# A change to a kernel

A Trainium2 kernel in Tile for eight cores. Each change is traced through the code before it is run; then its result is given, and at the end why.

## The inputs

From the reference program:

~~~python
D_MODEL = 1024
BATCH = 1
SEQ = 1024
DEPTH = 1
HEAD_DIM = 64
CONV_CH = 256
CONV_WIDTH = 31
N_Q_HEADS = 12
N_KV_HEADS = 4
Q_PER_KV = N_Q_HEADS // N_KV_HEADS
NSA_WIDTH = N_Q_HEADS * HEAD_DIM
MIX_WIDTH = CONV_CH + NSA_WIDTH
KV_WIDTH = N_KV_HEADS * HEAD_DIM
CMP_LEN = 32
CMP_STRIDE = 16
CMP_HIDDEN = 256
SEL_BLOCK = 64
SEL_TOPK = 8
WINDOW = 512
Q_BLOCK = 64
N_BRANCH = 3
FORCED_BONUS = 1000.0
D_FF = -(-8 * D_MODEL // (3 * 256)) * 256
IN_COLS = 2 * CONV_CH + NSA_WIDTH + 6 * KV_WIDTH + N_BRANCH * N_Q_HEADS
EPS = 1e-6
kernel_name = "hymba_conformer_nsa_alibi_trunk"
_drawn_inputs = setup_float32
def setup_float32(seed: int = 0) -> dict:
    key = jax.random.key(0)
    ks = jax.random.split(key, 20)
    f32 = jnp.float32
    def nrm(k, shape, scale):
        return jax.random.normal(k, shape, f32) * scale
    return {
        "x": nrm(ks[0], (BATCH, SEQ, D_MODEL), 1.0),
        "attn_norm": 1.0 + nrm(ks[1], (DEPTH, D_MODEL), 0.05),
        "w_in": nrm(ks[2], (DEPTH, D_MODEL, IN_COLS), D_MODEL ** -0.5),
        "conv_w": nrm(ks[3], (DEPTH, CONV_WIDTH, CONV_CH), CONV_WIDTH ** -0.5),
        "conv_b": nrm(ks[4], (DEPTH, CONV_CH), 0.01),
        "conv_ln_g": 1.0 + nrm(ks[5], (DEPTH, CONV_CH), 0.05),
        "conv_ln_b": nrm(ks[6], (DEPTH, CONV_CH), 0.01),
        "cmp_k_pe": nrm(ks[7], (DEPTH, CMP_LEN, HEAD_DIM), 0.1),
        "cmp_k_w1": nrm(ks[8], (DEPTH, CMP_LEN, HEAD_DIM, CMP_HIDDEN), (CMP_LEN * HEAD_DIM) ** -0.5),
        "cmp_k_w2": nrm(ks[9], (DEPTH, CMP_HIDDEN, HEAD_DIM), CMP_HIDDEN ** -0.5),
        "cmp_v_pe": nrm(ks[10], (DEPTH, CMP_LEN, HEAD_DIM), 0.1),
        "cmp_v_w1": nrm(ks[11], (DEPTH, CMP_LEN, HEAD_DIM, CMP_HIDDEN), (CMP_LEN * HEAD_DIM) ** -0.5),
        "cmp_v_w2": nrm(ks[12], (DEPTH, CMP_HIDDEN, HEAD_DIM), CMP_HIDDEN ** -0.5),
        "w_out": nrm(ks[13], (DEPTH, MIX_WIDTH, D_MODEL), MIX_WIDTH ** -0.5),
        "ffn_norm": 1.0 + nrm(ks[14], (DEPTH, D_MODEL), 0.05),
        "w_gate_up": nrm(ks[15], (DEPTH, D_MODEL, 2 * D_FF), D_MODEL ** -0.5),
        "w_down": nrm(ks[16], (DEPTH, D_FF, D_MODEL), D_FF ** -0.5),
        "final_norm": 1.0 + nrm(ks[17], (D_MODEL,), 0.05),
    }
def setup_float32(seed=0):
    import zlib
    import numpy as np
    out = dict(_drawn_inputs(seed))
    spreads = {}
    factors = {'conv_b': 8.0,
     'conv_ln_g': 2.922,
     'conv_ln_b': 21.595,
     'cmp_k_pe': 38.743,
     'cmp_v_pe': 2.899}
    for name, (base, spread) in spreads.items():
        noise = np.random.default_rng([zlib.crc32(name.encode()), seed]).standard_normal(out[name].shape)
        drawn = base * np.exp(spread * noise) if base else spread * noise
        out[name] = jnp.asarray(drawn.astype(out[name].dtype))
    for name, factor in factors.items():
        out[name] = (out[name] * factor).astype(out[name].dtype)
    return out
def setup_inputs():
    return {k: jnp.asarray(v).astype(jnp.bfloat16) for k, v in setup_float32(0).items()}
~~~

## The kernel

This version passes the check below.

~~~python
import math
import numpy as np
import ml_dtypes
from concourse import mybir
import concourse.bass as bass
from concourse.libnrt import PhysicalAddress, get_dma_mask_from_physical, logical_to_physical_core_id
A = mybir.AluOpType
AF = mybir.ActivationFunctionType
AX = mybir.AxisListType
BF = mybir.dt.bfloat16
F32 = mybir.dt.float32
P = 128
D = 1024
DFF = 2816
NEG = -1e30
G8 = [list(range(8))]
NHC = 22
NCH = 11
def input_shard_spec():
    return {}
def _slopes():
    def p2(m):
        s = 2.0 ** (-8.0 / m)
        return [s ** (i + 1) for i in range(m)]
    return np.asarray(p2(8) + p2(16)[0::2][:4], dtype=np.float32)
def _bf(a):
    return np.ascontiguousarray(np.asarray(a, dtype=np.float32).astype(ml_dtypes.bfloat16))
def _tables():
    sl = _slopes().reshape(4, 3)
    hi = sl.astype(ml_dtypes.bfloat16).astype(np.float32)
    lo = sl - hi
    tq = np.zeros((4, 16, 4, 3, 128), np.float32)
    for r, v in enumerate((hi, lo, hi, lo)):
        tq[:, r] = v[:, None, :, None]
    tq[:, 4] = 1.0
    tk = np.zeros((2, 64, 8, 2, 128), np.float32)
    j = np.arange(128)
    for h in range(2):
        for a in range(8):
            kt = a - 1 + h
            if kt >= 0:
                for b in range(2):
                    tk[h, 2 * kt + b, a, :, b * 64:(b + 1) * 64] = 1.0
            else:
                tk[h, 20, a] = NEG
            tk[h, 16, a] = 128.0 * kt
            tk[h, 17, a] = 128.0 * kt
            tk[h, 18, a] = j
            tk[h, 19, a] = j
    tk = tk[:, :22]
    tkc = np.zeros((64, 64), np.float32)
    tkc[16] = 16.0 * np.arange(64)
    tkc[17] = tkc[16]
    tkc[20, 63] = NEG
    q = np.arange(128)[:, None]
    k = np.arange(128)[None, :]
    caus = np.where(k <= q, 0.0, NEG)
    edge = np.where(k > q, 0.0, NEG)
    t128 = np.zeros((128, 128 + 256 + 256), np.float32)
    t128[:, :128] = np.eye(128)
    t128[:, 128:256] = caus
    t128[:, 256:384] = edge
    t128[:, 384:512] = caus.T
    t128[:, 512:] = edge.T
    th = np.zeros((2, 128, 4 * 64 + 2 * 16), np.float32)
    n = np.arange(64)[None, :]
    jb = np.arange(16)[None, :]
    for h in range(2):
        for i in range(4):
            t = 128 * (h + 2 * i) + np.arange(128)[:, None]
            th[h, :, i * 64:(i + 1) * 64] = np.where((16 * n + 31 <= t) & (n < 63), 0.0, NEG)
            if i >= 2:
                cur = t // 64
                f = np.where((jb == 0) | (jb == cur) | (jb == cur - 1), 1000.0, 0.0)
                f = np.where(jb <= cur, f, NEG)
                th[h, :, 256 + (i - 2) * 16:256 + (i - 1) * 16] = f
    hm = np.ones((8, 32, 1), np.float32)
    hm[0] = 0.0
    return dict(tq=_bf(tq.reshape(4, 16, 1536)), tk=_bf(tk.reshape(2, 22, 2048)), tkc=_bf(tkc),
                t128=_bf(t128), th=_bf(th), hm=hm)
def kernel(tc, ins, outs):
    nc = tc.nc
    out = outs[0]
    T = {k: nc.inline_tensor(v, name="tbl_" + k) for k, v in _tables().items()}
    V, S, PE, SY, GP = nc.vector, nc.scalar, nc.tensor, nc.sync, nc.gpsimd
    a_pid = S.partition_id()
    a_half = a_pid % 2
    v_pid = V.partition_id()
    v_half = v_pid % 2
    x2d = ins["x"][0]
    win = ins["w_in"][0]
    from contextlib import ExitStack
    es = ExitStack()
    with es:
        cst = es.enter_context(tc.sbuf_pool(name="cst", bufs=1))
        ps = es.enter_context(tc.psum_pool(name="ps", bufs=1))
        def s1(shape, dt=F32):
            return ps.tile(shape, dt, name="s1", tag="s1", bufs=2, padded_shape=None)
        def s2(shape, dt=F32):
            return ps.tile(shape, dt, name="s2", tag="s2", bufs=2)
        def cv(shape, dt=F32):
            return ps.tile(shape, dt, name="cv", tag="cv", bufs=1)
        def trp(shape, dt=BF):
            return ps.tile(shape, dt, name="trp", tag="trp", bufs=2)
        def unit(tag, n, name, dt=BF):
            return cst.tile([P, n], dt, name=name, tag=tag)
        def G(i, name):
            return unit(f"G{i}", 4096, name)[:]
        wout = cst.tile([P, 8, 1024], BF, name="wout", tag="wout")
        kaug = cst.tile([P, 8, 2, 128], BF, name="kaug")
        vaug = [cst.tile([P, 8, 65], BF, name=f"vaug{b}") for b in range(2)]
        qa = [cst.tile([P, 4, 3, 128], BF, name=f"qa{b}") for b in range(2)]
        kcaug = cst.tile([P, 64], BF, name="kcaug")
        vc = cst.tile([64, 64], BF, name="vc")
        gates = cst.tile([P, 4, 9], F32, name="gates")
        t128 = cst.tile([P, 640], BF, name="t128")
        th = cst.tile([P, 288], BF, name="th")
        ident = t128[:, 0:128]
        mQ = t128[:, 128:384].rearrange("p (m k) -> p m k", m=2)
        mT = t128[:, 384:640].rearrange("p (m k) -> p m k", m=2)
        xo = cst.tile([P, D], BF, name="xo")
        cola = cst.tile([8, 128], BF, name="cola")
        colsrc = cst.tile([106, 128], BF, name="colsrc")
        gan = cst.tile([P, 8], F32, name="gan")
        cols = cst.tile([P, 106], F32, name="cols")
        mixT = cst.tile([P, 8, 128], BF, name="mixT")
        gfin = cst.tile([P, D], BF, name="gfin")
        hT = cst.tile([P, 8, 160], BF, name="hT")
        hm = cst.tile([32, 1], F32, name="hm")
        cb = cst.tile([1, 256], BF, name="cb")
        onesr = cst.tile([1, 128], BF, name="onesr")
        w2 = cst.tile([P, 2, 2, 64], BF, name="w2")
        rC = cst.tile([P, 2, 8, 64], BF, name="rC")
        sC = unit("rO", 1536, "sC")[:, 0:1024].rearrange("p (s k u) -> p s k u", s=8, k=2)
        def v3(ap, a):
            return ap.rearrange("p (a f) -> p a f", a=a)
        wB = v3(G(0, "wB"), 8)
        def cut(lo, hi, c0, c1):
            return win[lo * 128:hi * 128, c0:c1].rearrange("(k p) f -> p k f", p=P)
        S.dma_start(out=xo[:], in_=x2d[bass.ds(a_pid * 128, 128), :])
        S.dma_start(out=t128[:, 0:128], in_=T["t128"][:, 0:128])
        S.dma_start(out=cola[:], in_=ins["attn_norm"][0].rearrange("(a b) -> a b", b=128))
        for kk in range(2):
            SY.dma_start(out=wB[:, kk * 4:kk * 4 + 4, 0:256], in_=cut(kk * 4, kk * 4 + 4, 1792, 2048))
            SY.dma_start(out=wB[:, kk * 4:kk * 4 + 4, 256:512], in_=cut(kk * 4, kk * 4 + 4, 2304, 2560))
        sy_pid = SY.partition_id()
        sy_half = sy_pid % 2
        sy_g = (sy_pid >> 1).with_bounds(min_val=0, max_val=3)
        wV = v3(G(1, "wV"), 8)
        wA = v3(G(2, "wA"), 8)
        w1 = [G(3 + i, f"w1{i}").rearrange("p (j f) -> p j f", j=16) for i in range(2)]
        wC = v3(G(7, "wC"), 8)
        diag = [G(8 + i, f"diag{i}")[:, 0:31 * 128].rearrange("p (k f) -> p k f", k=31) for i in range(2)]
        wQ = v3(unit("D0", 6144, "wQ")[:], 8)
        sQ = unit("D1", 6144, "sQ")[0:64, 0:3072].rearrange("p (s r u) -> p s r u", s=8, r=3)
        rQ = unit("D2", 6144, "rQ")[0:64, 0:3072].rearrange("p (s r u) -> p s r u", s=8, r=3)
        xhh = G(10, "xhh")
        xw = [xhh[:, 1040:2064].rearrange("p (k f) -> p k f", k=2), xhh[:, 0:1040].rearrange("p (k f) -> p k f", k=2)]
        sV = xhh[:, 2064:3160].rearrange("p (s f) -> p s f", s=8)
        dsc = unit("D3", 2048, "accpcs", F32)
        rV = dsc[:, 768:1536].bitcast(BF)[:, 0:1233].rearrange("p (s f) -> p s f", s=9)
        xh, hh = xhh[0:32, 0:1024], xhh[0:32, 1024:2048]
        wg = cst.tile([P, 8, 36], BF, name="wg")
        p1 = tc.sbuf_pool(name="p1", bufs=1)
        p1p = p1.__enter__()
        ss = cst.tile([P, 2], F32, name="ss")
        zt = cst.tile([P, 128], BF, name="zt")
        V.memset(zt[:], 0.0)
        eps = cst.tile([P, 1], F32, name="eps")
        V.memset(eps[:], 1e-6)
        ones = cst.tile([P, 128], BF, name="ones")
        V.memset(ones[:], 1.0)
        scr = cst.tile([P, 2], F32, name="scr")
        S.activation(scr[:, 0:1], eps[:], AF.Sqrt)
        def warm(n, tl=None, after=None):
            if n:
                wp = tl([P, 4, 128]) if tl else ps.tile([P, 4, 128], F32, name="wp", tag="po", bufs=1)
                for _ in range(n):
                    w_ = PE.matmul(wp[:], zt[:], zt[:].unsqueeze(1).to_broadcast([P, 4, 128]), start=True, stop=True)
                    if after is not None:
                        dep(w_, after, "keep the array clocked while the exchange is under way")
        warm(13)
        GP.memset(ss[:, 1:2], 1.0)
        V.memset(kaug[64:128], 0.0)
        V.memset(kaug[96:98], 1.0)
        GP.memset(qa[0][64:128], 0.0)
        GP.memset(qa[1][64:128], 0.0)
        SY.dma_start(out=xh, in_=x2d[bass.ds((sy_pid * 128 + 992) % 1024, 32), :])
        SY.dma_start(out=hm[:], in_=T["hm"][bass.ds(sy_pid, 1)].rearrange("a p o -> (a p) o"))
        for kk in range(4):
            SY.dma_start(out=wQ[:, kk * 2:kk * 2 + 2], in_=cut(kk * 2, kk * 2 + 2, 512, 1280))
        SY.dma_start(out=kaug[64:86].rearrange("p a b c -> p (a b c)"),
                     in_=T["tk"][bass.ds(sy_half, 1)].rearrange("a p f -> (a p) f"))
        for b in (1, 0):
            SY.dma_start(out=qa[b][80:96].rearrange("p a b c -> p (a b c)"),
                         in_=T["tq"][bass.ds(sy_g, 1)].rearrange("a p f -> (a p) f"))
        gatedA = []
        for kk in range(4):
            gatedA.append(SY.dma_start(out=wA[:, kk * 2:kk * 2 + 2], in_=cut(kk * 2, kk * 2 + 2, 1280, 1792)))
        SY.dma_start(out=t128[:, 128:], in_=T["t128"][:, 128:])
        GP.dma_start(out=colsrc[44:106], in_=ins["conv_w"][0].rearrange("k (c f) -> (k c) f", f=128))
        GP.dma_start(out=colsrc[0:8], in_=ins["ffn_norm"][0].rearrange("(a b) -> a b", b=128))
        GP.dma_start(out=colsrc[8:10], in_=ins["conv_ln_g"][0].rearrange("(a b) -> a b", b=128))
        GP.dma_start(out=colsrc[10:12], in_=ins["conv_ln_b"][0].rearrange("(a b) -> a b", b=128))
        GP.dma_start(out=colsrc[12:28], in_=ins["cmp_k_pe"][0].rearrange("(a l) d -> a (l d)", l=2))
        GP.dma_start(out=colsrc[28:44], in_=ins["cmp_v_pe"][0].rearrange("(a l) d -> a (l d)", l=2))
        gatedV = []
        for kk in range(2):
            gatedV.append(SY.dma_start(out=wV[:, kk * 4:kk * 4 + 4, 0:256], in_=cut(kk * 4, kk * 4 + 4, 2048, 2304)))
            gatedV.append(SY.dma_start(out=wV[:, kk * 4:kk * 4 + 4, 256:512], in_=cut(kk * 4, kk * 4 + 4, 2560, 2816)))
        gatedV.append(SY.dma_start(out=wg[:], in_=cut(0, 8, 2816, 2852)))
        gated = []
        for i, nm in enumerate(("cmp_k_w1", "cmp_v_w1")):
            for kk in range(4):
                gated.append(SY.dma_start(out=w1[i][:, kk * 4:kk * 4 + 4],
                             in_=ins[nm][0][kk * 8:kk * 8 + 8].rearrange("(j two) d h -> (two d) j h", two=2)))
        for i, nm in enumerate(("cmp_k_w2", "cmp_v_w2")):
            SY.dma_start(out=w2[:, i], in_=ins[nm][0].rearrange("(t p) d -> p t d", p=P))
        SY.dma_start(out=th[:], in_=T["th"][bass.ds(sy_half, 1)].rearrange("a p f -> (a p) f"))
        SY.dma_start(out=kcaug[64:128], in_=T["tkc"][:, :])
        SY.dma_start(out=cb[:], in_=ins["conv_b"][:, :])
        gatedC = gated[4:]
        for kk in range(4):
            gatedC.append(SY.dma_start(out=wC[:, kk * 2:kk * 2 + 2], in_=cut(kk * 2, kk * 2 + 2, 0, 512)))
        later = []
        for kk in range(4):
            later.append(SY.dma_start(out=wout[:, 2 * kk:2 * kk + 2],
                                      in_=ins["w_out"][0][kk * 256:(kk + 1) * 256].rearrange("(k p) f -> p k f", p=P)))
        later.append(SY.dma_start(out=gfin[:], in_=ins["final_norm"][None, :].to_broadcast([P, D])))
        def dep(after, before, why):
            tc.add_manual_dep(after.ins, before.ins.name,
                              mybir.DependencyInfo(mybir.DependencyClass.Sync, mybir.DependencyReason.DATA), reason=why)
        for b in range(2):
            GP.memset(vaug[b][:, :, 64:65], 1.0)
        GP.memset(onesr[:], 1.0)
        GP.memset(vc[:], 0.0)
        GP.memset(kcaug[0:64], 0.0)
        I32 = mybir.dt.int32
        def rstd_newton(dst, var, n):
            w = cst.tile([P, 4], F32, name="nw", tag="nw", bufs=2)
            a_, t_ = w[0:n, 0:1], w[0:n, 1:2]
            V.tensor_scalar(a_, var, 1e-6, None, A.add)
            V.tensor_scalar(t_.bitcast(I32), a_.bitcast(I32), 1, None, A.logical_shift_right)
            V.tensor_scalar(dst.bitcast(I32), t_.bitcast(I32), -1, 0x5F3759DF, A.mult, A.add)
            for _ in range(3):
                V.tensor_tensor(t_, dst, dst, A.mult)
                V.tensor_tensor(t_, t_, a_, A.mult)
                V.tensor_scalar(t_, t_, -0.5, 1.5, A.mult, A.add)
                V.tensor_tensor(dst, dst, t_, A.mult)
        def rstd_of(dst, ss, n):
            S.activation(dst, ss, AF.Sqrt, scale=1.0 / D, bias=eps[0:n])
            V.reciprocal(dst, dst)
        rs = cst.tile([P, 2], F32, name="rs")
        h = p1p.tile([P, D], BF, name="h")
        sq = p1p.tile([P, D], BF, name="sq")
        S.activation(sq[:], xo[:], AF.Square, accum_out=ss[:, 0:1])
        S.activation(hh, xh, AF.Square, accum_out=ss[0:32, 1:2])
        tp = trp([P, 8])
        PE.transpose(tp[:], cola[:], ident[0:8, 0:8])
        V.tensor_copy(gan[:], tp[:])
        rstd_of(rs[:, 0:1], ss[:, 0:1], P)
        V.tensor_scalar(h[:], xo[:], rs[:, 0:1], None, A.mult)
        def transposed(dst, src, gain):
            for z, tl in enumerate((trp, s1)):
                tp = tl([P, 4, 128], BF)
                for k in range(4):
                    PE.transpose(tp[:, k], src[:, (4 * z + k) * 128:(4 * z + k + 1) * 128], ident)
                V.tensor_tensor(dst[:, 4 * z:4 * z + 4], tp[:],
                                gain[:, 4 * z:4 * z + 4].unsqueeze(2).to_broadcast([P, 4, 128]), A.mult)
        transposed(hT[:, :, 32:160], h, gan)
        warm(3)
        rstd_of(rs[0:32, 1:2], ss[0:32, 1:2], 32)
        V.tensor_scalar(hh, xh, rs[0:32, 1:2], hm[:, 0:1], A.mult, A.mult)
        S.activation(scr[0:32, 1:2], rs[0:32, 1:2], AF.Exp, scale=0.0)
        def halo():
            tp = trp([P, 8, 32])
            for k in range(8):
                PE.transpose(tp[:, k], hh[:, k * 128:(k + 1) * 128], ident[0:32, 0:32])
            V.tensor_tensor(hT[:, :, 0:32], tp[:], gan[:].unsqueeze(2).to_broadcast([P, 8, 32]), A.mult)
        def hTo(k):
            return hT[:, k, 32:160]
        sK = p1p.tile([64, 8, 2, 128], BF, name="sK")
        rK = p1p.tile([64, 9, 2, 128], BF, name="rK")
        GP.memset(rK[:, 0:1], 0.0)
        GP.memset(rV[:, 0:1], 0.0)
        def a2a(dst, src, pat, stream, **kw):
            with tc.collective(replica_groups=G8, shared_outs=[dst], sems=1, stream=stream) as cc:
                (recv,) = cc.sems
                inc = cc.remote_dma_broadcast_einops(dst, src, remote_sem=recv, **{kw.get("kind", "rearrange"): pat})
                cc.wait_inc(recv, inc, acquire=[dst])
        def evac(i, dst, src, scale=None):
            if i == 0:
                return V.tensor_copy(dst, src) if scale is None else V.tensor_scalar(dst, src, scale, None, A.mult)
            return S.copy(dst, src) if scale is None else S.activation(dst, src, AF.Copy, scale=scale)
        pks = [s1([P, 2, 128]) for _ in range(2)]
        for kk in range(2):
            for t in range(2):
                for b in range(2):
                    for k in range(4 * kk, 4 * kk + 4):
                        PE.matmul(pks[t][:, b], wB[:, k, b * 256 + t * 128:b * 256 + (t + 1) * 128], hTo(k),
                                  start=(k == 0 and b == 0), stop=(k == 7 and b == 1))
        for t in range(2):
            for gh in range(2):
                g0 = 4 * t + 2 * gh
                ke = evac(t, sK[:, g0:g0 + 2].rearrange("p h b u -> p h (b u)"),
                          pks[t][gh * 64:(gh + 1) * 64].rearrange("p b u -> p (b u)").unsqueeze(1)
                          .to_broadcast([64, 2, 256]))
        a2a(rK[:, 1:9], sK[:], "R p S b u -> S p R b u", "k")
        sQv = sQ.rearrange("p (g h) r u -> p g h r u", h=2)
        pqs = [s2([P, 3, 128]) for _ in range(2)]
        for kk in range(4):
            for z in range(2):
                for t in range(3):
                    for k in range(2 * kk, 2 * kk + 2):
                        PE.matmul(pqs[z][:, t], wQ[:, k, (3 * z + t) * 128:(3 * z + t + 1) * 128], hTo(k),
                                  start=(k == 0 and t == 0), stop=(k == 7 and t == 2))
        for z in range(2):
            for e in range(6):
                hd = 6 * z + e
                qe = evac(z, sQv[:, hd // 3, :, hd % 3, :],
                          pqs[z][(e % 2) * 64:(e % 2) * 64 + 64, e // 2].unsqueeze(1).to_broadcast([64, 2, 128]), 0.125)
        a2a(rQ, sQ, "R p S r u -> S p R r u", "q")
        mis = unit("D0", 6144, "mis")
        pcT = mis[0:64, 2048:3584].rearrange("p (a f) -> p a f", a=12)
        sO = mis[:, 3584:5120].rearrange("p (s f) -> p s f", s=8)
        halo()
        def align_q(b, e, half):
            src = rQ.rearrange("p (i h) r u -> p i h (r u)", h=2)[:, :, bass.ds(half, 1), :].rearrange("p i h f -> p (i h) f")
            (e.tensor_copy if b else e.copy)(qa[b][0:64].rearrange("p i r u -> p i (r u)"), src)
        V.tensor_copy(kaug[0:64].rearrange("p a b c -> p a (b c)"),
                      rK[:].rearrange("p a b c -> p a (b c)")[:, bass.ds(v_half, 8), :])
        align_q(1, V, v_half)
        tp = trp([P, 106])
        PE.transpose(tp[:], colsrc[:], ident[0:106, 0:106])
        V.tensor_copy(cols[:], tp[:])
        cwh = cst.tile([P, 62], F32, name="cwh")
        V.tensor_scalar(cwh[:], cols[:, 44:106], 0.5, None, A.mult)
        cwv = cwh[:].rearrange("p (k c) -> p c k", c=2)
        pcs2 = [trp([P, 2, 128], F32) for _ in range(2)]
        for kk in range(4):
            for t in range(2):
                for kind in range(2):
                    for k in range(2 * kk, 2 * kk + 2):
                        PE.matmul(pcs2[t][:, kind], wA[:, k, kind * 256 + t * 128:kind * 256 + (t + 1) * 128], hTo(k),
                                  start=(k == 0 and kind == 0), stop=(k == 7 and kind == 1))
        for t in range(2):
            pc = pcs2[t]
            pcv = pc[:].rearrange("p k (u two) -> p (k u) two", two=2)
            for gh in range(2):
                for par in range(2):
                    g0 = 4 * t + 2 * gh
                    ce = evac(1, sC[par * 64:(par + 1) * 64, g0:g0 + 2].rearrange("p h k u -> p h (k u)"),
                              pcv[gh * 64:(gh + 1) * 64, :, par].unsqueeze(1).to_broadcast([64, 2, 128]))
        a2a(rC[:], sC, "R p S k u -> S p k R u", "c")
        for xs, ev_ in ((gatedA, ke), (gatedV, qe), (gated[:4], ce)):
            for x in xs:
                dep(x, ev_, "bulk weights after the exchanges")
        def align_v(b):
            return S.copy(vaug[b][:, :, 0:64], rV[:, bass.ds(a_half, 8), b * 64:(b + 1) * 64])
        align_q(0, S, a_half)
        def align_gates():
            V.tensor_copy(gates[:], rV[:, 1:9, 128:137].rearrange("p (i h) f -> p i h f", h=2)[:, :, bass.ds(v_half, 1), :]
                          .rearrange("p i h f -> p (i h) f"))
            S.activation(gates[:], gates[:], AF.Tanh, scale=0.5)
            V.tensor_scalar(gates[:], gates[:], 0.5, 0.5, A.mult, A.add)
        gv = gates[:].rearrange("p i (r b) -> p i r b", b=3)
        p1.__exit__(None, None, None)
        def build_diags(lo, hi):
            for n_ in range(lo, hi):
                ct, k0 = n_ // 8, n_ % 8 * 4
                kn = min(4, 31 - k0)
                dep(GP.tensor_tensor(diag[ct][:, k0:k0 + kn], ident.unsqueeze(1).to_broadcast([P, kn, 128]),
                                     cwv[:, ct, k0:k0 + kn].unsqueeze(2).to_broadcast([P, kn, 128]), A.mult),
                    ce, "exchanges before the diagonals")
        wgu = [G(c, f"wgu{c}").rearrange("p (k u f) -> p k u f", k=8, u=2) for c in range(NCH)]
        atc = tc.sbuf_pool(name="at", bufs=1, reuse_waits="tile")
        at = atc.__enter__()
        def wgu_load(t, c):
            for u in range(2):
                later.append(SY.dma_start(out=t[:, :, u],
                             in_=ins["w_gate_up"][0][:, u * DFF + c * 256:u * DFF + (c + 1) * 256]
                             .rearrange("(k p) f -> p k f", p=P)))
        def proj_v():
            pg = ps.tile([P, 36], F32, name="pg", tag="po", bufs=1)
            for k in range(8):
                mm = PE.matmul(pg[:], hTo(k), wg[:, k], start=(k == 0), stop=(k == 7))
                if k == 0:
                    dep(mm, first["mm"], "scores of the first unit come first")
            yield
            sVv = sV.rearrange("p (g h) f -> p g h f", h=2)
            S.copy(sVv[:, :, :, 128:137],
                   pg[:].rearrange("p (g f) -> p g f", g=4).unsqueeze(2).to_broadcast([P, 4, 2, 9]))
            for gh in range(2):
                pv_ = s2([P, 2, 2, 64])
                for k in range(8):
                    mm = PE.matmul(pv_[:], hTo(k), wV[:, k].rearrange("p (b g f) -> p g b f", b=2, g=4)[:, 2 * gh:2 * gh + 2],
                              start=(k == 0), stop=(k == 7))
                    if k == 0:
                        dep(mm, first["mm"], "scores of the first unit come first")
                    if k == 3:
                        yield
                yield
                ve = S.copy(sVv[:, gh * 2:gh * 2 + 2, :, 0:128],
                            pv_[:].rearrange("p g b f -> p g (b f)").unsqueeze(2).to_broadcast([P, 2, 2, 128]))
            a2a(rV[:, 1:9], sV, "R p S f -> S p R f", "v")
            for x in gatedC:
                dep(x, ve, "bulk weights after the exchanges")
            build_diags(6, 16)
            yield
        first = {}
        pev = cols[:, 12:44].rearrange("p (k z j) -> p k z j", k=2, z=2)
        for z in range(2):
            dep(GP.tensor_copy(xw[z][:, :, 504 + 8 * z:512 + 8 * z], pev[:, :, z]), ce, "exchange first")
        build_diags(0, 6)
        def load_xw():
            rCf = rC[:].rearrange("p k r u -> p k (r u)")
            V.tensor_copy(xw[0][:, :, 0:504], rCf[:, :, 0:504])
            V.tensor_copy(xw[1][:, :, 0:512], rCf)
        def compress(kind):
            if kind == 0:
                load_xw()
            yield
            pH = s1([P, 2, 64])
            for t in range(2):
                for j in range(16):
                    PE.matmul(pH[:, t], w1[kind][:, j, t * 128:(t + 1) * 128],
                              xw[j // 8][:, kind, j:j + 63 * 8 + 1:8], start=(j == 0), stop=(j == 15))
                    if j == 7:
                        yield
                yield
            hp = at.tile([P, 2, 64], F32, name="hp", tag="hp", bufs=1)
            eh = at.tile([P, 2, 64], F32, name="eh", tag="eh", bufs=1)
            hs = at.tile([P, 2, 64], BF, name="hs", tag="hs", bufs=1)
            V.tensor_copy(hp[:, :, 63:64], pH[:, :, 63:64])
            V.tensor_tensor(hp[:, :, 0:63], pH[:, :, 0:63], hp[:, :, 63:64].to_broadcast([P, 2, 63]), A.add)
            S.activation(eh[:, :, 0:63], hp[:, :, 0:63], AF.Tanh, scale=0.5)
            V.scalar_tensor_tensor(hs[:, :, 0:63], eh[:, :, 0:63], 1.0, hp[:, :, 0:63], A.add, A.mult)
            yield
            pkc = s1([64, 64])
            if kind == 0:
                for t in range(2):
                    PE.matmul(pkc[:, 0:63], w2[:, 0, t], hs[:, t, 0:63], start=(t == 0), stop=(t == 1))
                S.activation(kcaug[0:64, 0:63], pkc[:, 0:63], AF.Copy, scale=0.5)
            else:
                for t in range(2):
                    PE.matmul(pkc[0:63, :], hs[:, t, 0:63], w2[:, 1, t], start=(t == 0), stop=(t == 1))
                S.activation(vc[0:63], pkc[0:63, :], AF.Copy, scale=0.5)
            yield
        yTs = []
        def conv_a():
            yT = at.tile([P, 2, 160], BF, name="yT")
            ev = at.tile([P, 2, 160], F32, name="ev")
            puw = [cv([P, 2, 160]), s2([P, 2, 160])]
            for t in range(4):
                for k in range(8):
                    PE.matmul(puw[t // 2][:, t % 2], wC[:, k, t * 128:(t + 1) * 128], hT[:, k, :],
                              start=(k == 0), stop=(k == 7))
                    if k == 3:
                        yield
                yield
            S.activation(ev[:], puw[1][:], AF.Tanh, scale=0.5)
            V.scalar_tensor_tensor(yT[:], ev[:], 1.0, puw[0][:], A.add, A.mult)
            yield
            yTs.append(yT)
        def conv_b():
            yT = yTs[0]
            pcv_ = cv([P, 256])
            for ct in range(2):
                o_ = pcv_[:, ct * 128:(ct + 1) * 128]
                for k in range(31):
                    PE.matmul(o_, yT[:, ct, 2 + k:130 + k], diag[ct][:, k], start=(k == 0), stop=False)
                    if k % 8 == 7:
                        yield
                PE.matmul(o_, onesr[:], cb[:, ct * 128:(ct + 1) * 128], start=False, stop=True)
            bst = at.tile([P, 6], F32, name="bst")
            mv = at.tile([P, 2], F32, name="mv")
            crs = at.tile([P, 1], F32, name="crs")
            V.bn_stats(bst[:], pcv_[:])
            V.bn_aggr(mv[:], bst[:])
            rstd_newton(crs[:], mv[:, 1:2], P)
            yn = at.tile([P, 256], BF, name="yn")
            V.tensor_scalar(yn[:], pcv_[:], mv[:, 0:1], crs[:, 0:1], A.subtract, A.mult)
            yTs.append(yn)
        def conv_c():
            yn = yTs[1]
            tp = trp([P, 2, 128])
            for ct in range(2):
                PE.transpose(tp[:, ct], yn[:, ct * 128:(ct + 1) * 128], ident)
            lnh = at.tile([P, 4], F32, name="lnh")
            V.tensor_scalar(lnh[:], cols[:, 8:12], 0.5, None, A.mult)
            yl = at.tile([P, 2, 128], F32, name="yl")
            ye = at.tile([P, 2, 128], F32, name="ye")
            for ct in range(2):
                V.tensor_scalar(yl[:, ct], tp[:, ct], lnh[:, ct:ct + 1], lnh[:, 2 + ct:3 + ct], A.mult, A.add)
            th_ = S.activation(ye[:], yl[:], AF.Tanh)
            V.scalar_tensor_tensor(mixT[:, 0:2], ye[:], 1.0, yl[:], A.add, A.mult)
            return th_
        acc = dsc[:, 0:768].rearrange("p (i f) -> p i f", i=4)
        pT = {}
        def tiles_of(br, i):
            return list(range(0 if br == 0 else max(0, 2 * i - 3), 2 * i + 2))
        def pass1(br, i):
            tl = tiles_of(br, i)
            nchk = (len(tl) + 3) // 4
            mx = at.tile([P, 3, 2], F32, name="mx", tag="mx", bufs=3)
            for r in range(3):
                for c in range(nchk):
                    sub = tl[c * 4:c * 4 + 4]
                    pt = s1([P, 512])
                    w = len(sub) * 128
                    masks = [(2 * i + 1, 0)] + ([(2 * i - 3, 1)] if br == 1 and 2 * i - 3 >= 0 else [])
                    masks = [(a, m) for a, m in masks if a in sub]
                    mm = PE.matmul(pt[:, 0:w], qa[br][:, i, r], kaug[:, sub[0]:sub[-1] + 1, br],
                                   start=True, stop=(not masks))
                    for mi, (a, m) in enumerate(masks):
                        o0 = (a - sub[0]) * 128
                        PE.matmul(pt[:, o0:o0 + 128], ident, mQ[:, m], start=False, stop=(mi == len(masks) - 1))
                    V.tensor_reduce(mx[:, r, c:c + 1], pt[:, 0:w], AX.X, A.max)
                    first["mm"] = mm
                    yield
            if nchk == 2:
                m1 = at.tile([P, 3], F32, name="m1", tag="m1", bufs=2)
                V.tensor_tensor(m1[:], mx[:, :, 0], mx[:, :, 1], A.max)
                m1 = m1[:]
            else:
                m1 = mx[:, :, 0]
            nm = at.tile([P, 3, 2], BF, name="nm", tag="nm", bufs=3)
            V.tensor_scalar(nm[:, :, 0], m1, -1.0, None, A.mult)
            V.scalar_tensor_tensor(nm[:, :, 1], m1, -1.0, nm[:, :, 0], A.mult, A.subtract)
            yield
            tp = trp([2, 3, 128])
            for r in range(3):
                PE.transpose(tp[:, r], nm[:, r], ident)
            S.copy(qa[br][96:98, i], tp[:])
        def pass2(br, i):
            tl = tiles_of(br, i)
            pt_ = at.tile([P, 8, 384], BF, name="pT", tag="pT", bufs=2)
            pT[(br, i)] = pt_
            for z, a in enumerate(tl):
                m = 0 if a == 2 * i + 1 else (1 if br == 1 and a == 2 * i - 3 else None)
                p2_ = s2([P, 384])
                PE.matmul(p2_[:], kaug[:, a, br], qa[br][:, i].rearrange("p r u -> p (r u)"),
                          start=True, stop=(m is None))
                if m is not None:
                    PE.matmul(p2_[:].rearrange("p (r u) -> p r u", r=3), ident,
                              mT[:, m].unsqueeze(1).to_broadcast([P, 3, 128]), start=False, stop=True)
                S.activation(pt_[:, z], p2_[:], AF.Exp)
                if z % 2:
                    yield
        def gate_bc(i, b):
            return gv[:, i, :, b]
        seen = [0] * 4
        fin = []
        def contribute(i, src, coef, last):
            seen[i] += 1
            bc = coef.unsqueeze(2).to_broadcast([P, 3, 64])
            if seen[i] == 1:
                V.tensor_tensor(acc[:, i].rearrange("p (r f) -> p r f", r=3), src, bc, A.mult)
                return
            tmp = at.tile([P, 192], F32, name="tmpo", tag="tmpo", bufs=2)
            V.tensor_tensor(tmp[:].rearrange("p (r f) -> p r f", r=3), src, bc, A.mult)
            if seen[i] == 2:
                GP.tensor_tensor(acc[:, i], acc[:, i], tmp[:], A.add)
            else:
                fin.append((V if last else GP).tensor_tensor(
                    sO.rearrange("p (i h) f -> p i h f", h=2)[:, i], tmp[:].unsqueeze(1).to_broadcast([P, 2, 192]),
                    acc[:, i].unsqueeze(1).to_broadcast([P, 2, 192]), A.add))
        def pv(br, i):
            tl = tiles_of(br, i)
            pt_ = pT[(br, i)]
            po = ps.tile([P, 3, 65], F32, name="po", tag="po", bufs=1)
            for r in range(3):
                for z, a in enumerate(tl):
                    PE.matmul(po[:, r], pt_[:, z, r * 128:(r + 1) * 128], vaug[br][:, a],
                              start=(z == 0), stop=(z == len(tl) - 1))
                yield
            cf = at.tile([P, 3], F32, name="cf", tag="cf", bufs=2)
            V.reciprocal(cf[:], po[:, :, 64])
            V.tensor_tensor(cf[:], cf[:], gate_bc(i, 1 if br == 0 else 2), A.mult)
            contribute(i, po[:, :, 0:64], cf[:], (br, i) == units[-1])
        pcbs = []
        aligned = []
        def align_vs():
            align_v(1)
            align_gates()
            last_al = align_v(0)
            aligned.append(last_al)
            for x in later:
                dep(x, last_al, "bulk loads after the first exchanges")
            yield
        def cmp_scores():
            cm = at.tile([P, 12], F32, name="cm")
            scs = []
            for hf in range(2):
                sc = (cv, s2)[hf]([P, 6, 64])
                scs.append(sc)
                for z in range(2):
                    i = hf * 2 + z
                    for r in range(3):
                        PE.matmul(sc[:, z * 3 + r], qa[1][:, i, r], kcaug[:], start=True, stop=False)
                        PE.matmul(sc[:, z * 3 + r], ident, th[:, i * 64:(i + 1) * 64], start=False, stop=True)
                    yield
                V.tensor_reduce(cm[:, hf * 6:hf * 6 + 6], sc[:], AX.X, A.max)
                yield
            V.tensor_scalar(cm[:], cm[:], -1e20, None, A.max)
            yield
            pcs = dsc[:, 768:1536].rearrange("p (a n) -> p a n", n=64)
            for hf in range(2):
                hs_ = slice(hf * 6, hf * 6 + 6)
                V.tensor_tensor(pcs[:, hs_], scs[hf][:], cm[:, hs_].unsqueeze(2).to_broadcast([P, 6, 64]), A.subtract)
                yield
            S.activation(pcs, pcs, AF.Exp)
            cs = at.tile([P, 12], F32, name="cs")
            V.tensor_reduce(cs[:], pcs, AX.X, A.add)
            yield
            V.tensor_scalar(cs[:], cs[:], 1e-30, None, A.max)
            yield
            V.reciprocal(cs[:], cs[:])
            yield
            GP.tensor_tensor(pcs, pcs, cs[:].unsqueeze(2).to_broadcast([P, 12, 64]), A.mult)
            yield
            pcb = at.tile([P, 12, 64], BF, name="pcb")
            GP.tensor_copy(pcb[:], pcs)
            yield
            pv4 = pcs.rearrange("p (i r) n -> p i r n", r=3)
            ph = at.tile([P, 2, 64], F32, name="ph")
            V.tensor_tensor(ph[:], pv4[:, 2:4, 0], pv4[:, 2:4, 1], A.add)
            yield
            V.tensor_tensor(ph[:], ph[:], pv4[:, 2:4, 2], A.add)
            yield
            imp = at.tile([P, 2, 16], F32, name="imp")
            V.tensor_reduce(imp[:], ph[:].rearrange("p i (j e) -> p i j e", e=4), AX.X, A.add)
            yield
            V.tensor_tensor(imp[:, :, 1:16], imp[:, :, 1:16], ph[:, :, 3:60:4], A.add)
            yield
            V.tensor_tensor(imp[:], imp[:], th[:, 256:288].rearrange("p (i j) -> p i j", i=2), A.add)
            yield
            t8 = at.tile([P, 2, 8], F32, name="t8")
            rep = at.tile([P, 2, 16], F32, name="rep")
            sb = at.tile([P, 2, 16], BF, name="sb")
            for i in range(2):
                V.max(t8[:, i], imp[:, i])
                V.match_replace(rep[:, i], t8[:, i], imp[:, i], -3e30)
            V.tensor_tensor(rep[:], rep[:], imp[:], A.is_equal)
            yield
            V.tensor_scalar(sb[:], rep[:], NEG, None, A.mult)
            yield
            tp = trp([16, 2, 128])
            for i in range(2):
                PE.transpose(tp[:, i], sb[:, i], ident)
            for i in range(2):
                V.tensor_copy(qa[0][64:80, 2 + i], tp[:, i].unsqueeze(1).to_broadcast([16, 3, 128]))
            pcbs.append(pcb)
        def cmp_pv():
            pcb = pcbs[0]
            for hf in range(2):
                tp = trp([64, 6, 128])
                for z in range(6):
                    PE.transpose(tp[:, z], pcb[:, hf * 6 + z], ident)
                S.copy(pcT[:, hf * 6:hf * 6 + 6], tp[:])
                yield
            for i in range(4):
                po = ps.tile([P, 3, 64], F32, name="po", tag="po", bufs=1)
                for r in range(3):
                    PE.matmul(po[:, r], pcT[:, i * 3 + r], vc[:], start=True, stop=True)
                contribute(i, po[:], gate_bc(i, 0), False)
                yield
        units = [(1, 1), (1, 2), (1, 3), (0, 1), (0, 0), (0, 3), (0, 2), (1, 0)]
        class Fill:
            def __init__(self, g):
                self.g = g
            def step(self):
                if self.g is not None:
                    try:
                        next(self.g)
                    except StopIteration:
                        self.g = None
            def drain(self):
                while self.g is not None:
                    self.step()
        NB = 8
        for c in range(NB):
            wgu_load(wgu[c], c)
        def chain(*fs):
            for f in fs:
                yield from f()
        def weave(fill, nf, *gens):
            gens = [g for g in gens if g[0] is not None]
            rnd = 0
            while gens:
                for g in list(gens):
                    if rnd < g[1]:
                        continue
                    try:
                        next(g[0])
                    except StopIteration:
                        gens.remove(g)
                for _ in range(nf):
                    fill.step()
                rnd += 1
        U = len(units)
        fc, fv = Fill(chain(proj_v, lambda: compress(0), align_vs, cmp_scores, lambda: compress(1), conv_a)), None
        weave(fc, 0, (pass1(*units[0]), 0))
        weave(fc, 0, (pass1(*units[1]), 0))
        for _ in range(6):
            fc.step()
        for ui in range(U + 1):
            if ui == 1:
                while not aligned:
                    fc.step()
            if ui == 3:
                while not pcbs:
                    fc.step()
            if ui == 6:
                fc.drain()
            weave(fc, 2,
                  (pass1(*units[ui + 2]) if ui + 2 < U else None, 0),
                  (pass2(*units[ui]) if ui < U else None, 0),
                  (pv(*units[ui - 1]) if ui >= 1 else None, 0),
                  (cmp_pv() if ui == 5 else None, 2))
        Fill(conv_b()).drain()
        rO = unit("rO", 1536, "rO")[:].rearrange("p (s f) -> p s f", s=8)
        a2a(rO, sO, "R p S f -> S p R f", "o")
        conv_tanh = conv_c()
        atc.__exit__(None, None, None)
        later.clear()
        for c in range(NB, NCH):
            wgu_load(wgu[c], c)
        wdt = []
        for c, n in ((0, 6), (1, 6), (2, 6), (3, 4)):
            wd = v3(unit(f"D{c}", n * 1024, f"wd{c}")[:], n)
            for z in range(n):
                wdt.append(wd[:, z])
            for z in range(0, n, 2):
                later.append(SY.dma_start(out=wd[:, z:z + 2],
                             in_=ins["w_down"][0][(c * 6 + z) * 128:(c * 6 + z + 2) * 128, :]
                             .rearrange("(k p) f -> p k f", p=P)))
        at = es.enter_context(tc.sbuf_pool(name="ff", bufs=1, reuse_waits="tile"))
        oc = at.tile([P, 4, 192], BF, name="oc")
        ocp = V.tensor_copy(oc[:], rO.rearrange("p (g h) f -> p g h f", h=2)[:, :, bass.ds(v_half, 1), :]
                      .rearrange("p g h f -> p (g h) f"))
        for x in later:
            dep(x, ocp, "rest of the weights after the exchange")
        ocf = oc[:].rearrange("p g f -> p (g f)")
        x2 = at.tile([P, D], F32, name="x2")
        sq2 = at.tile([P, D], BF, name="sq2")
        fs = at.tile([P, 5], F32, name="fs")
        frs = at.tile([P, 2], F32, name="frs")
        def rstd2(dst, s0, s1_):
            a_ = at.tile([P, 1], F32, name="sa", tag="sa", bufs=2)
            V.tensor_scalar(a_[:], s0, 1.0 / D, 1e-6, A.mult, A.add)
            S.activation(dst, s1_, AF.Sqrt, scale=1.0 / D, bias=a_[:])
            V.reciprocal(dst, dst)
        def preload_sqrt():
            dep(S.activation(fs[:, 4:5], eps[:], AF.Sqrt), conv_tanh, "one change of function table")
        preload_sqrt()
        x2b = at.tile([P, D], BF, name="x2b")
        rsb = at.tile([P, 128], F32, name="rsb")
        pxs = [s2([P, 512]), s2([P, 512])]
        warm(5, s1, fin[-1])
        for z, tl in enumerate((trp, s1)):
            tp = tl([P, 3, 128], BF)
            for t in range(3):
                PE.transpose(tp[:, t], ocf[:, (3 * z + t) * 128:(3 * z + t + 1) * 128], ident)
            evac(z, mixT[:, 2 + 3 * z:5 + 3 * z], tp[:])
        for f in range(2):
            for k in (2, 3, 4, 5, 6, 7, 0, 1):
                PE.matmul(pxs[f][:], mixT[:, k], wout[:, k, f * 512:(f + 1) * 512], start=(k == 2), stop=(k == 1))
            fl = slice(f * 512, (f + 1) * 512)
            V.tensor_tensor(x2b[:, fl], pxs[f][:], xo[:, fl], A.add)
            S.activation(sq2[:, fl], x2b[:, fl], AF.Square, accum_out=fs[:, f:f + 1])
            if f == 0:
                V.tensor_tensor(x2[:, fl], pxs[f][:], xo[:, fl], A.add)
        h2T = at.tile([P, 8, 128], BF, name="h2T")
        transposed(h2T[:], x2b, cols)
        wp = ps.tile([P, 512], F32, name="wp", tag="po", bufs=1)
        for _ in range(4):
            PE.matmul(wp[:], zt[:], sq2[:, 0:512], start=True, stop=True)
        rstd2(frs[:, 0:1], fs[:, 0:1], fs[:, 1:2])
        V.tensor_tensor(x2[:, 512:], pxs[1][:], xo[:, 512:], A.add)
        dg = at.tile([P, 2, 128], BF, name="dg")
        V.tensor_scalar(dg[:, 0], ident, frs[:, 0:1], None, A.mult)
        V.scalar_tensor_tensor(dg[:, 1], ident, frs[:, 0:1], dg[:, 0], A.mult, A.subtract)
        def rstd_rows():
            rb = ps.tile([P, 128], F32, name="rb", tag="po", bufs=1)
            for z in range(2):
                PE.matmul(rb[:], ones[:], dg[:, z], start=(z == 0), stop=(z == 1))
            S.copy(rsb[:], rb[:])
        act = at.tile([P, NHC, 128], BF, name="act")
        for c in range(NCH):
            pgu = s1([P, 2, 2, 128])
            for u in range(2):
                for z in range(2):
                    for k in range(8):
                        PE.matmul(pgu[:, u, z], wgu[c][:, k, u, z * 128:(z + 1) * 128], h2T[:, k],
                                  start=(k == 0), stop=(k == 7))
            if c == 0:
                rstd_rows()
            gg = at.tile([P, 4, 128], F32, name="gg", tag="gg", bufs=2)
            V.tensor_tensor(gg[:], pgu[:].rearrange("p u z t -> p (u z) t"),
                            rsb[:].unsqueeze(1).to_broadcast([P, 4, 128]), A.mult)
            S.activation(gg[:, 0:2], gg[:, 0:2], AF.Silu)
            V.tensor_tensor(act[:, 2 * c:2 * c + 2], gg[:, 2:4], gg[:, 0:2], A.mult)
        preload_src = gg
        S.activation(fs[:, 4:5], preload_src[:, 0, 0:1], AF.Sqrt, scale=0.0, bias=eps[:])
        x3 = at.tile([P, D], F32, name="x3")
        yo = x2b
        for f in range(2):
            fl = slice(f * 512, (f + 1) * 512)
            pd = s2([P, 512])
            for k in range(NHC):
                PE.matmul(pd[:], act[:, k], wdt[k][:, fl], start=(k == 0), stop=(k == NHC - 1))
            V.tensor_tensor(x3[:, fl], pd[:], x2[:, fl], A.add)
            S.activation(sq2[:, fl], x3[:, fl], AF.Square, accum_out=fs[:, 2 + f:3 + f])
            if f == 0:
                GP.tensor_tensor(x3[:, fl], x3[:, fl], gfin[:, fl], A.mult)
        rstd2(frs[:, 1:2], fs[:, 2:3], fs[:, 3:4])
        S.activation(yo[:, 0:256], x3[:, 0:256], AF.Copy, scale=frs[:, 1:2])
        V.tensor_scalar(yo[:, 256:512], x3[:, 256:512], frs[:, 1:2], None, A.mult)
        for q in range(2, 4):
            ql = slice(q * 256, (q + 1) * 256)
            V.scalar_tensor_tensor(yo[:, ql], x3[:, ql], frs[:, 1:2], gfin[:, ql], A.mult, A.mult)
        rY = wout
        rYq = [wout[:].rearrange("p k f -> p (k f)")[:, q * 2048:(q + 1) * 2048].rearrange("p (r f) -> p r f", r=8)
               for q in range(4)]
        NQ = 4
        qls = [slice(q * 256, (q + 1) * 256) for q in range(NQ)]
        with tc.collective(replica_groups=G8, shared_outs=[rY[:]], sems=NQ, stream="y") as cc:
            recv = list(cc.sems)
            for arm in tc.SwitchCoreId([mybir.EngineType.Pool]):
                me = arm.logical % 8
                node = arm.node_id_4
                def mask_of(r):
                    return get_dma_mask_from_physical(logical_to_physical_core_id(arm.logical - me + r, node),
                                                      logical_to_physical_core_id(arm.logical - me, node))
                if me == 0:
                    cc.wait_entry_barrier(synchronizes=[rY[:]])
                    for q, ql in enumerate(qls):
                        cc.wait_inc(recv[q], sum(mask_of(r).bit_count() for r in range(1, 8)), acquire=[rYq[q]])
                else:
                    root = PhysicalAddress.from_phys(logical_to_physical_core_id(arm.logical - me, node), node_id=node)
                    for q, ql in enumerate(qls):
                        cc.remote_dma(rYq[q][:, me], yo[:, ql], remote_sem=recv[q], dma_engine_mask=mask_of(me),
                                      pid=root.pnc, routing_id=root.rid)
        for q, ql in enumerate(qls):
            (SY if q % 2 == 0 else S).dma_start(out=out[0, 0:128, ql], in_=yo[:, ql])
        for q, ql in enumerate(qls):
            (SY if q % 2 == 0 else S).dma_start(out=out[0, 128:1024, ql].rearrange("(r p) f -> p r f", p=P),
                                                in_=rYq[q][:, 1:8])
~~~

## The check

Each version is built for the chip and then run in the instruction-level simulator with its race detector on. The run must end, and the outputs must be finite and agree with the reference within bounds. A version can fail by a data race, a semaphore race, a deadlock, NaN or inf, wrong values, a read of memory that it has not written, or a refusal by the build. The simulator fills memory that was never written with NaN and refuses most reads of bytes that still belong to an earlier tile. Tile gives a tile its slot at its first write; tiles of one tag take their slots in the order in which the code first writes them, while other ready work may be reordered; a deadlock over slots is found when the kernel is built. The race detector takes semaphore waits and drains, with what follows from them, as order. Queue order serves between TensorE's matmuls and transposes, except in the row-tile case below; on another engine it does not order a compute instruction's write after an earlier compute instruction's read, whatever the distance. It also counts as data races, when nothing orders them, two engines on one PSUM bank and 32-partition quadrant, reads included; two matmuls from different row tiles of one tiling mode into one bank and quadrant; and two Pool instructions in which different Q7 cores both read or both write the same 16 partitions, the cores being counted from each operand's start partition. A wait on an engine's compute instruction covers its earlier compute instructions. Most reads of SBUF or PSUM bytes last written under another tensor's name are refused, padding included.

## Change 1, to the kernel above

~~~diff
--- before.py
+++ after.py
@@ -713,11 +713,11 @@
                     fc.step()
             if ui == 6:
                 fc.drain()
-            weave(fc, 2,
+            weave(fc, 2 if ui < 3 else 1,
                   (pass1(*units[ui + 2]) if ui + 2 < U else None, 0),
                   (pass2(*units[ui]) if ui < U else None, 0),
                   (pv(*units[ui - 1]) if ui >= 1 else None, 0),
-                  (cmp_pv() if ui == 5 else None, 2))
+                  (cmp_pv() if ui == 6 else None, 2))
         Fill(conv_b()).drain()
         rO = unit("rO", 1536, "rO")[:].rearrange("p (s f) -> p s f", s=8)
         a2a(rO, sO, "R p S f -> S p R f", "o")
~~~

### Trace

1. The diff, in order. Hunk line one: `weave(fc, 2 if ui < 3 else 1, ...)` halves the `fc.step()` calls per round from `ui` = 3 on; it moves the trace positions of `conv_a` (PSUM tags cv, s2; tiles yT, ev, `wC`). Line two: `cmp_pv()` starts at `ui == 6` instead of 5; it touches tags trp and po, `pcT` and `sO` in `mis`, `acc`, tag tmpo and the counter `seen`. No shape or tile is new.

2. Question: can slower filling put a read before its write? `cmp_scores` is forced by `if ui == 3: while not pcbs: fc.step()` before the weave of that trip, and trips 0 to 2 keep rate 2. The first use of its selection rows is `pass1(0,3)` at `ui` = 3, after `V.tensor_copy(qa[0][64:80, 2 + i], ...)`, which precedes `pcbs.append(pcb)`. `(0,1)` and `(0,0)` use columns 1 and 0, left at the memset. The order is kept.

3. Remaining fill from `ui` = 3. The step that appends `pcb` also runs on into `compress(1)` up to its first yield. At most about 6 more yields in `compress(1)` and 9 in `conv_a` remain. Trip 3: `pass1(0,3)` has 8 tiles, two chunks, 6 + 1 yields and a stop, so 8 rounds and 8 steps. Trip 4: `pass1(0,2)`, 6 tiles, two chunks, again 8. Trip 5: five rounds from `pass1(1,0)` or `pass2(0,3)`, so 5 steps. The sum, 21, covers the remainder; besides, `if ui == 6: fc.drain()` stands before the weave.

4. `cmp_pv` reads `vc` and `pcbs[0]`. `S.activation(vc[0:63], ...)` is in `compress(1)`, traced before `conv_a`, hence before trip 6. Row 63 comes from `GP.memset(vc[:], 0.0)`. `gv` was written by `align_gates`, forced at `ui == 1`. Every operand has its writer ahead.

5. Tag po has one buffer. Could a `cmp_pv` tile be first written while the `pv` tile is still open, making a cycle? At `ui` = 6, `pv(0,3)` yields after r = 0, 1, 2 in rounds 0, 1, 2, and in round 3 does the reciprocal and `contribute`. `cmp_pv`, with start 2, transposes hf = 0 in round 2 and hf = 1 in round 3; its first po comes in round 4. The `pv` tile has had its last access in trace order. Later `cmp_pv` tiles are written and read inside one call each. Rounds 4 to 7 serve i = 0 to 3, round 8 stops; trip 7 opens the next `pv` after that. No hold is nested.

6. Tags s1 and s2, two buffers each. `pH` is held over several yields while `pt` tiles of `pass1` rotate through the other slot; each `pt` is reduced before its yield. `puw[1]` is first written at t = 2 and held until `S.activation(ev[:], puw[1][:], ...)`; with rate 1 more `p2_` tiles pass meanwhile, each written and read by `Exp` in the same step. No finishing instruction of `pH` or `puw[1]` needs a `p2_` or `pt` result that is stuck behind it. Tag cv: `scs[0]` ended in `cmp_scores`; `pcv_` follows the drain. That is slower perhaps, but not cyclic.

7. `wgu_load(wgu[7], 7)` precedes the `wC` reads of `conv_a` in the code, sharing tag G7. It waits for `wC` to be released; `conv_a` needs only `wC` from `gatedC`, queued earlier on SY, and `hT`. Delaying `conv_a` lengthens this wait without closing a loop.

8. Sum order, by hand. i = 0: `(0,0)` at trip 5, cmp at 6, `(1,0)` at 8. i = 1: `(1,1)`, `(0,1)`, cmp third. i = 2: `(1,2)`, cmp, `(0,2)` at 7. i = 3: `(1,3)`, `(0,3)` in round 3 of trip 6, cmp in round 7 third. Each i gets exactly three, the first with `A.mult` into `acc`, the third into `sO`. Against the old order only i = 3 swaps its second and third addends, an fp32 rounding matter. All `sO` slices are written before `a2a(rO, sO, ...)`.

9. `fin[-1]` is still the V write of `(1,0)` at trip 8, so `warm(5, s1, fin[-1])` keeps its meaning. Pool work in `contribute` starts at partition 0 on all operands, so the same core serves the same partitions. The Trainium skill warns that successive Pool instructions are no barrier between cores; here no core reads another's partitions, and V to GP goes through tile-tracked waits.

10. `mis` takes the D0 slot of `wQ` at its first write; with cmp later, `pcT` and `sO` both begin at trip 6, well after the `wQ` matmuls, and `wd0` comes after the a2a. Tag trp: at trip 6 there is no `pass1` (index 8 equals `U`), so `cmp_pv` has both buffers.

11. Weighing: no fault was found. The riskiest access is the `cmp_pv` read of `vc`, covered by `fc.drain()` at `ui == 6` whatever the fill rate; next is the single po buffer, closed by start round 2. The forecast is a pass.

Verdict before the run: it passes the check (chance of passing: 93 in 100).

### Result

The version passed the check.

## Why change 1 passed

A near version deadlocked:

~~~text
concourse.bass_interp.DeadlockException: Deadlock detected!
Tile po_1188 (needed by I-1189, InstMatmult from kernel.py::665) is waiting for a slot of tag 'po' (without tag= or offset=, a tile's tag is its name) of pool 'ps' (bufs=1); all of that tag's slots are held by po_1134.
If the tiles on a line above must be live at the same time, raise bufs= for their tag or give some of them another tag.
Core 0, ins I-1190, InstMatmult from kernel.py::665 deadlocked waiting for instruction I-1189, InstMatmult from kernel.py::665 to start in instruction I-1190
[cut]
~~~

From that version to this one:

~~~diff
--- before.py
+++ after.py
@@ -718,5 +718,5 @@
                   (pass2(*units[ui]) if ui < U else None, 0),
                   (pv(*units[ui - 1]) if ui >= 1 else None, 0),
-                  (cmp_pv() if ui == 6 else None, 0))
+                  (cmp_pv() if ui == 6 else None, 2))
         Fill(conv_b()).drain()
         rO = unit("rO", 1536, "rO")[:].rearrange("p (s f) -> p s f", s=8)
~~~

The tightest place is tag `po`, which has `bufs=1`. At `ui == 6`, `pv(0,3)` writes its tile in rounds 0 to 2 and reads it only in round 3, through `V.reciprocal` and `contribute`. In this version `(cmp_pv() if ui == 6 else None, 2)` puts the two groups of six transposes in rounds 2 and 3 and the first compressed `po` tile in round 4, after the last read of the earlier tile. Rounds 4 to 7 then open and read one tile per call.

The near version differs only in the start, 0. Its first compressed tile falls in round 2, one round before that reciprocal. The message says so: `po_1188` waits for a slot held by `po_1134`. Counting the names and instructions in trace order from the `pv(0,3)` tile to the first `cmp_pv` tile gives 53 in between, which matches 1135 to 1187. By the code, the loop closes on tag `tmpo`, whose tiles are first written in code order: the last read of the `pv(0,3)` tile is the multiply in `contribute` that writes its `tmpo` tile, and that write must follow the earlier `tmpo` write of `cmp_pv` for i = 0, which reads the new `po` tile. The printed part of the message does not show that leg.

The deciding rule is one slot per tag with `bufs=1`, from the code and the message. The slower fill is covered by `fc.drain()` at `ui == 6`.

On a chip. No chip run of this version is shown, and a pass in the simulator leaves that open.

The trace in hindsight. The forecast was right. Step 5 decided it: the first compressed `po` tile in round 4, the `pv(0,3)` tile finished in round 3; the near run confirms that a start two rounds earlier fails. Recounted and agreeing: at most 6 and 9 remaining yields and 8 + 8 + 5 = 21 steps in step 3, three contributions for each `i` in step 8 with only `i` = 3 reordered, and no `pass1` in trip 6 in step 10. Steps 6 and 7 closed their slot questions partly by assertion that no loop exists for `s1`, `s2` and G7; the pass settles those for the build and the simulator. Nothing rested on left-out lines.

To carry over. When a generator is moved to another trip or start round of a weave, list by round the first write and last read of each tile of a single-buffer tag, and check that the new tile's first write comes after the old tile's last read in trace order, or else that this last read does not depend on the new tile's write by any route, for example through its operands or through the write order of another tag.
